# A change to a kernel

A Trainium2 kernel in Tile. Each change is traced through the code before it is run; then its result is given, and at the end why.

## The inputs

From the reference program:

~~~python
D_MODEL = 1024
BATCH = 1
SEQ = 512
DEPTH = 2
ATT_HEADS = 8
ATT_KV_HEADS = 2
HEAD_DIM = 64
IDX_HEADS = 8
IDX_DIM = 64
TOPK_MAX = 256
Q_BLOCK = 128
ROPE_THETA = 10000.0
RWKV_HEADS = 4
RWKV_HEAD = 64
RWKV_DECAY_LORA = 32
RWKV_A_LORA = 32
RWKV_MV_LORA = 32
RWKV_GATE_LORA = 64
RWKV_GN_EPS = 64e-5
GDN_HEADS = 4
GDN_HEAD = 64
GDN_CONV = 4
GDN_CHUNK = 64
D_FF = 2816
NORM_EPS = 1e-6
ATT_W = ATT_HEADS * HEAD_DIM
KV_W = ATT_KV_HEADS * HEAD_DIM
RWKV_W = RWKV_HEADS * RWKV_HEAD
GDN_W = GDN_HEADS * GDN_HEAD
MIX_W = ATT_W + RWKV_W + GDN_W
ATT_SPLITS = (ATT_W, KV_W, KV_W, IDX_HEADS * IDX_DIM, IDX_DIM, IDX_HEADS)
RWKV_SPLITS = (RWKV_W, RWKV_W, RWKV_W, RWKV_DECAY_LORA, RWKV_A_LORA, RWKV_GATE_LORA)
GDN_SPLITS = (GDN_W, GDN_W, GDN_W, GDN_W, GDN_HEADS, GDN_HEADS)
RWKV_IN = sum(RWKV_SPLITS)
GROUP_SPLITS = (sum(ATT_SPLITS), RWKV_IN, sum(GDN_SPLITS))
IN_W = sum(GROUP_SPLITS)
GRID_W = 64
CTX_LEN = 256
N_EVEN = (DEPTH + 1) // 2
N_ODD = DEPTH // 2
def setup_inputs(seed=0):
    out = dict(first_inputs(seed))
    for name, value in second_inputs(seed + 1).items():
        if name != "x":
            out[name + "_2"] = value
    return out
def setup_inputs(seed=0):
    import zlib
    import numpy as np
    out = dict(_drawn_inputs(seed))
    spreads = {}
    factors = {'att_q_norm': 8.0,
     'att_k_norm': 8.0,
     'rwkv_a0': 3.08,
     'rwkv_gn_w': 5.625,
     'rwkv_gn_b': 5.206,
     'rwkv_v0': 8.0,
     'rwkv_v_down': 7.233,
     'rwkv_v_up': 7.099,
     'gdn_o_norm': 4.679,
     'ctx_2': 6.401,
     'ada_b_2': 2.751,
     'norm1_g_2': 2.783,
     'norm2_g_2': 4.311,
     'q_norm_g_2': 8.0,
     'kv_norm_g_2': 8.0,
     'q_gain_2': 8.0,
     'k_gain_2': 8.0}
    for name, (base, spread) in spreads.items():
        noise = np.random.default_rng([zlib.crc32(name.encode()), seed]).standard_normal(out[name].shape)
        drawn = base * np.exp(spread * noise) if base else spread * noise
        out[name] = __import__('jax').numpy.asarray(drawn.astype(out[name].dtype))
    for name, factor in factors.items():
        out[name] = (out[name] * factor).astype(out[name].dtype)
    return out
~~~

## The kernel

This version passes the check below. Parts that the changes do not touch are left out, as marked.

~~~python
from contextlib import ExitStack, contextmanager
import math
import numpy as np
import concourse.bass as bass
import concourse.tile as tile
from concourse import mybir
from concourse._compat import with_exitstack
F32 = mybir.dt.float32
F32R = mybir.dt.float32r
I32 = mybir.dt.int32
BF16 = mybir.dt.bfloat16
AF = mybir.ActivationFunctionType
ALU = mybir.AluOpType
AX = mybir.AxisListType
D = 1024
T = 512
F = 2816
KD = D // 128
NF = F // 128
SL = 1024
EPS = 1e-6
# ... lines 22 to 25 left out
BANKS = {"pj": 2, "c": 2, "a": 2, "x": 2}
def _const_table():
    i = np.arange(128)
    same = (i[:, None] // 64) == (i[None, :] // 64)
# ... lines 30 to 39 left out
    p2 = np.arange(T)
# ... lines 41 to 76 left out
def bc(ap, shape):
    return ap.to_broadcast(shape)
class Net:
    def __init__(self, ctx, tc, cst):
        self.ctx, self.tc, self.nc = ctx, tc, tc.nc
        nc = self.nc
        self.xp = ctx.enter_context(tc.tile_pool(name="xp", bufs=1))
        self.sm = ctx.enter_context(tc.tile_pool(name="sm", bufs=2))
        self.fp = ctx.enter_context(tc.tile_pool(name="fp", bufs=1))
        self.wraw = ctx.enter_context(tc.tile_pool(name="wraw", bufs=3))
        self.whi = ctx.enter_context(tc.tile_pool(name="whi", bufs=2))
        self.wlo = ctx.enter_context(tc.tile_pool(name="wlo", bufs=2))
        self.ps = ctx.enter_context(tc.tile_pool(name="ps", bufs=1, space=bass.MemoryType.PSUM))
        self.dr = ctx.enter_context(tc.tile_pool(name="dr", bufs=1, space=bass.MemoryType.DRAM))
        self.cst = self.xp.tile([128, _CN], F32, name="cst")
        self.reset = self.xp.tile([128, T], BF16, name="reset")
        nc.gpsimd.memset(self.reset, 1.0)
        nc.gpsimd.memset(self.reset[:, 0:T:64], 0.0)
        self.uid = 0
        self.tags = ["cag"[i % 3] for i in range(33)] + ["c", "a"] * 5 + ["g"]
        self.tag = "w"
        self.base = 0
        self.next = {}
    def phase(self):
        self.base += 400000
        self.next = {}
        self.tc.cur_priority = self.base
    @contextmanager
    def stream(self, tag, level):
        old, pri = self.tag, self.tc.cur_priority
        key = (tag, level)
        self.tag, self.tc.cur_priority = tag, self.next.get(key, self.base + int(level * 40000))
        yield
        self.next[key] = self.tc.cur_priority
        self.tag, self.tc.cur_priority = old, pri
    def c(self, name):
        o, n = _CO[name]
        return self.cst[:, o:o + n]
    def f(self, name="f", dt=F32, tag=None):
        tag = tag or self.tag
        return self.fp.tile([128, T], dt, tag=tag, name=name, bufs=BUFS[tag])
    def bank(self, name="bank", tag=None):
        tag = tag or {"w": "pj", "g": "x"}.get(self.tag, self.tag)
        return self.ps.tile([128, 512], F32, tag=tag, name=name, bufs=BANKS[tag])
    def s(self, shape, name, bufs=2):
        return self.sm.tile(shape, F32, tag=f"{self.tag}_{name}", name=name, bufs=bufs)
    def slab(self, src, k, n):
        nc = self.nc
        raw = self.wraw.tile([128, SL], F32, tag="wraw", name="wraw")
        hi = self.whi.tile([128, SL], F32R, tag="whi", name="whi")
        lo = self.wlo.tile([128, SL], F32R, tag="wlo", name="wlo")
        nc.sync.dma_start(out=raw[:, :k * n].rearrange("p (k n) -> p k n", k=k), in_=src)
        nc.scalar.copy(out=hi[:, :k * n], in_=raw[:, :k * n])
# ... lines 130 to 137 left out
    def split(self, src, hi, lo):
        self.nc.scalar.copy(out=hi, in_=src)
        self.nc.vector.tensor_sub(out=lo, in0=src, in1=hi.bitcast(F32))
    def rsqrt(self, src, n, eps):
        nc = self.nc
        v, y, t = self.s([128, n], f"rsv{n}"), self.s([128, n], f"rsy{n}"), self.s([128, n], f"rst{n}")
        nc.vector.tensor_scalar(out=v, in0=src, scalar1=eps, scalar2=None, op0=ALU.add)
        nc.vector.tensor_scalar(out=y.bitcast(I32), in0=v.bitcast(I32), scalar1=-0.5, scalar2=float(0x5f3759df),
                                op0=ALU.mult, op1=ALU.add)
        for _ in range(3):
            nc.vector.tensor_mul(out=t, in0=y, in1=y)
# ... lines 149 to 155 stand in the diff
            hi.append(self.f(f"xh{k}", F32R, "xs"))
            lo.append(self.f(f"xl{k}", F32R, "xs"))
# ... lines 158 to 167 stand in the diff
            nc.tensor.matmul(b[:, 2 * t:2 * t + 2], lhsT=acc[:, t * 128:(t + 1) * 128], rhs=self.c(ones),
                             start=(t == 0), stop=(t == nt - 1))
        rc = self.rsqrt(b[:, 0:2 * nt:2], nt, eps)
        b = self.bank("rb", tag)
# ... lines 172 to 177 stand in the diff
    def sumsq(self, xs, w=T):
        nc = self.nc
        acc = None
        for x in xs:
            sq = self.f("sq")
            nc.scalar.activation(out=sq[:, :w], in_=x, func=AF.Square)
            if acc is not None:
                nc.vector.tensor_add(out=sq[:, :w], in0=acc[:, :w], in1=sq[:, :w])
            acc = sq
# ... lines 187 to 205 stand in the diff
        xh, xl, r = xs
        hh, hl = [], []
        for f0 in range(0, NF, 2):
            tags = ("pj", "pj", "c", "c") if f0 % 4 == 0 else ("a", "a", "x", "x")
            pb = [[self.bank("pg", tags[2 * i + j]) for j in range(2)] for i in range(2)]
            for k0 in range(0, KD, 4):
                for j, w in enumerate((wg, wu)):
                    wh, wl = self.slab(w[k0 * 128:(k0 + 4) * 128, f0 * 128:(f0 + 2) * 128].rearrange("(k p) n -> p k n", p=128), 4, 256)
                    for i in range(2):
                        c = slice(i * 128, (i + 1) * 128)
                        for k in range(4):
                            self.mm3(pb[i][j], wh[:, k, c], wl[:, k, c], xh[k0 + k], xl[k0 + k], k0 + k == 0, k0 + k == KD - 1)
            for i in range(2):
                t1, t2 = self.f("t1"), self.f("t2")
                if r is not None:
                    nc.vector.tensor_mul(out=t1, in0=pb[i][0], in1=r)
                    nc.scalar.activation(out=t1, in_=t1, func=AF.Silu)
                    nc.vector.tensor_mul(out=t2, in0=pb[i][1], in1=r)
                    nc.vector.tensor_mul(out=t2, in0=t1, in1=t2)
                else:
                    nc.scalar.activation(out=t1, in_=pb[i][0], func=AF.Silu)
                    nc.vector.tensor_mul(out=t2, in0=pb[i][1], in1=t1)
                for l in (hh, hl):
                    l.append(self.f("h", F32R, self.tags[len(hh) + len(hl)]))
                self.split(t2, hh[-1], hl[-1])
        self.down(x, hh, hl, wd, list(range(NF)), scale)
    def down(self, x, hh, hl, w, order, scale, first="a"):
        nc = self.nc
        nk = len(order)
        for half in range(2):
            pb = [self.bank(f"pd{d}", t) for d, t in enumerate(("a", "a", "x", "x") if (half == 0) == (first == "a") else ("pj", "pj", "c", "c"))]
            for i0 in range(0, nk, 2):
                f0 = order[i0]
                wh, wl = self.slab(w[f0 * 128:(f0 + 2) * 128, half * 512:(half + 1) * 512]
                                   .rearrange("(k p) n -> p k n", p=128), 2, 512)
                for k, d in [(k, d) for k in range(2) for d in range(4)] if i0 < nk - 2 else [(k, d) for d in range(4) for k in range(2)]:
                    c = slice(d * 128, (d + 1) * 128)
                    self.mm3(pb[d], wh[:, k, c], wl[:, k, c], hh[f0 + k], hl[f0 + k], i0 + k == 0, i0 + k == nk - 1)
            for d in range(4):
                dd = half * 4 + d
                sc = scale if isinstance(scale, float) else scale[:, dd:dd + 1]
# ... lines 247 to 253 stand in the diff
        self.sm = net.sm
        (self.xh, self.xl, self.r), self.rc = net.split_x(x, self.p("mix_norm"))
        xd = n.dr.tile([128, KD, T], F32, name=f"xd{l}")
        for k in range(KD):
            nc.sync.dma_start(out=xd[:, k], in_=x[k])
        self.lp = net.xp.tile([128, 256], F32, tag="lp", name="lp")
        nc.scalar.dma_start(out=self.lp, in_=lup)
        if l:
            self.v_down, self.v_up = v_down, v_up
        self.kr = []
        self.y, self.yh, self.yl = [None] * 8, [None] * 8, [None] * 8
        chain = lambda tag="c", level=0: n.stream(tag, level)
        def go(part, tag="c", level=0):
            with n.stream(tag, level):
# ... lines 268 to 278 stand in the diff
            for t in range(1, 4):
                self.index(t)
        go(r0)
        go(r1, "a")
        go(at, "g", 1)
        with chain():
            self.gdn_in()
        go(g0)
        go(r0)
        go(at, "g", 1)
        go(g1, "a")
        go(r1, "a")
        go(g0)
        go(g1, "a")
        go(fill, "w", 4)
        with chain("g", 1):
            self.att(0, "x", "x")
            self.att(1, "x", "x")
        go(g0)
        go(g1, "a")
        go(fill, "w", 4)
        with chain("g", 1):
            self.att(2, "x", "pj")
        go(fill, "w", 4)
# ... lines 303 to 309 stand in the diff
                n.split(self.y[i], self.yh[i], self.yl[i])
        x[:] = [n.f("x", tag="x") for _ in range(KD)]
        with n.stream("w", 5):
            for k in range(KD):
                nc.sync.dma_start(out=x[k], in_=xd[:, k])
            net.down(x, self.yh, self.yl, w_out, [4, 5, 6, 7, 0, 1, 2, 3], 1.0, "p")
    def p(self, name, j=None):
        o, n = _PO[name]
        return self.par[:, o:o + n] if j is None else self.par[:, o + j:o + j + 1]
    def proj_fm(self, c0, n=128):
        with self.n.stream("w", 2):
            wh, wl = self.n.slab(self.w_in[:, c0:c0 + n].rearrange("(k p) n -> p k n", p=128), KD, n)
            b = self.n.bank("pf")
            for k in range(KD):
                self.n.mm3(b[:n], wh[:, k], wl[:, k], self.xh[k], self.xl[k], k == 0, k == KD - 1)
            P = self.n.f("pz")
            self.nc.vector.tensor_mul(out=P[:n], in0=b[:n], in1=self.r[:n])
        return P
    def proj_tm(self, c0, evac, tiles=range(4)):
        with self.n.stream("w", 2):
            bs = [self.n.bank("pt") for _ in range(2)]
            for kh in range(2):
                wh, wl = self.n.slab(self.w_in[kh * 512:(kh + 1) * 512, c0:c0 + 256].rearrange("(k p) n -> p k n", p=128), 4, 256)
                for j, t in enumerate(tiles):
                    o = bs[j // 2][:, (j % 2) * 256:(j % 2 + 1) * 256]
                    for k in range(4):
                        kk = kh * 4 + k
                        ts = slice(t * 128, (t + 1) * 128)
# ... lines 338 to 346 left out
        self.nc.tensor.transpose(out, in_, self.n.c("ident")[:in_.shape[0], :in_.shape[0]])
# ... lines 348 to 354 left out
        nc.scalar.copy(out=self.xt, in_=b[:, :320].rearrange("p (t c) -> p t c", t=4))
# ... lines 356 to 377 left out
    def stack_q(self, x):
# ... lines 379 to 383 left out
        for e in range(2):
            q = self.n.f("qs", F32R)
            src = b[e * 64:(e + 1) * 64]
# ... lines 387 to 390 left out
    def proj_q(self, c0, tiles=range(4)):
# ... lines 392 to 396 left out
    def index_in(self):
        nc, n = self.nc, self.n
        sm = self.sm
        cd = n.c("cosd").rearrange("p (t c) -> p t c", t=4)
        sd = n.c("sind").rearrange("p (t c) -> p t c", t=4)
        ki2 = n.f("ki2").rearrange("p (t a c) -> p t a c", t=4, a=2)
        for t in range(4):
            self.rope(self.xt[:, t, 0:64], cd[:, t], sd[:, t], 1, ki2[:, t, 0:1, :])
            nc.gpsimd.tensor_copy(out=ki2[:, t, 1, :], in_=ki2[:, t, 0, :])
        b = n.bank("kiT")
        for t in range(4):
            self.tr(b[:, t * 128:(t + 1) * 128], ki2[:, t].rearrange("p a c -> p (a c)"))
        self.kih, self.kil = n.f("kih", F32R), n.f("kil", F32R)
        n.split(b, self.kih, self.kil)
        ws, self.wabs, self.wsgn = [n.s([128, 4, 8], f"ws{j}", 1) for j in range(3)]
        nc.vector.tensor_scalar(out=ws, in0=self.xt[:, :, 64:72], scalar1=8 ** -0.5 * 64 ** -0.5, scalar2=None, op0=ALU.mult)
        nc.vector.scalar_tensor_tensor(out=self.wabs, in0=ws, scalar=-1.0, in1=ws, op0=ALU.mult, op1=ALU.max)
        nc.vector.tensor_scalar(out=self.wsgn, in0=ws, scalar1=0.0, scalar2=2.0, op0=ALU.is_ge, op1=ALU.mult)
        nc.vector.tensor_scalar(out=self.wsgn, in0=self.wsgn, scalar1=-1.0, scalar2=None, op0=ALU.add)
        self.qi = self.proj_q(80, range(1, 4))
        self.cd, self.sd = cd, sd
        mk = n.xp.tile([128, 1152], BF16, tag="px", name="msk")
        self.msk = [n.c("cm"), mk[:, 0:256], mk[:, 256:640], mk[:, 640:1152]]
    def index(self, t):
# ... lines 421 to 424 left out
        acc = n.f("acc")
# ... lines 426 to 440 left out
    def att_in(self):
        nc, n, sm = self.nc, self.n, self.sm
# ... lines 443 to 475 left out
        self.qsc = n.s([128, 32], "qsc", 1)
        nc.vector.tensor_scalar(out=self.qsc, in0=qrs, scalar1=0.125, scalar2=None, op0=ALU.mult)
        self.o = []
    def att_out(self):
        n = self.n
        for i in range(4):
            self.yh[i], self.yl[i] = n.f(f"yh{i}", F32R, "xs"), n.f(f"yl{i}", F32R, "xs")
            for t in range(4):
                ts = slice(t * 128, (t + 1) * 128)
                n.split(self.o[t][:, i * 128:(i + 1) * 128], self.yh[i][:, ts], self.yl[i][:, ts])
    def att(self, t, sb, pb):
        nc, n, sm = self.nc, self.n, self.sm
# ... lines 488 to 490 left out
        mx, nb, se, ri = [n.s([128, 8], f"sx{j}") for j in range(4)]
        o = n.bank("o", "x")
        qsc = self.qsc
        for g in range(2):
            p = [n.f("p", tag="x") for _ in range(4)]
            dg = [n.sm.tile([128, 128], F32, tag="dg", name="dg", bufs=4) for _ in range(4)]
            for r in range(4):
# ... lines 498 to 504 left out
                hs = slice(h, h + 1)
                nc.vector.scalar_tensor_tensor(out=nb[:, hs], in0=mx[:, hs], scalar=-1.0, in1=qsc[:, c], op0=ALU.mult, op1=ALU.mult)
                nc.scalar.activation(out=p[r][:, :w], in_=p[r][:, :w], func=AF.Exp, bias=nb[:, hs],
                                     scale=qsc[:, c], accum_out=se[:, hs])
                nc.vector.reciprocal(out=ri[:, hs], in_=se[:, hs])
                nc.scalar.activation(out=dg[r], in_=n.c("ident"), func=AF.Copy, scale=ri[:, hs])
            for s in range(t + 1):
# ... lines 512 to 515 left out
                pT = n.f("pT", tag="x")
# ... lines 517 to 523 left out
        nc.scalar.copy(out=self.o[t], in_=o)
    def half(self, name):
        return [self.n.f(name).rearrange("p (i c) -> p i c", i=4) for _ in range(2)]
    def core(self, G, R, KH, RT, PC, extra=None, beta=None):
        nc, n, sm = self.nc, self.n, self.sm
# ... lines 529 to 535 left out
        for th in range(2):
# ... lines 537 to 543 left out
        for s in range(15):
            a, m = 15 - s, s + 1
            tt = t16[:, :a * m].rearrange("p (r c) -> p r c", r=a)
# ... lines 547 to 553 left out
        xs = [xs2[:, a * 128:(a + 1) * 128].rearrange("p (i c) -> p i c", i=8) for a in range(2)]
# ... lines 555 to 564 left out
        for th in range(2):
# ... lines 566 to 578 left out
        for _ in range(3):
# ... lines 580 to 595 left out
        for th, u, e in blocks:
# ... lines 597 to 602 left out
        for th in range(2):
# ... lines 604 to 626 left out
        for th, u, e in blocks:
# ... lines 628 to 646 left out
        self.nc.scalar.copy(out=w.rearrange("p (i c) -> p i c", i=8), in_=bc(y.rearrange("p (i o) -> p i o", o=1), [128, 8, 64]))
# ... lines 648 to 658 left out
        P = self.proj_fm(c0)
# ... lines 660 to 669 left out
        lo = self.lo = n.f("lo", tag="w")
# ... lines 671 to 700 left out
    def rwkv(self, hp):
# ... lines 702 to 711 left out
        cs = n.f("cs")
# ... lines 713 to 735 left out
        for th in range(2):
            nc.vector.scalar_tensor_tensor(out=AR[th][:, :, 0, :], in0=hv(kkn, th), scalar=-1.0, in1=hv(e1, th), op0=ALU.mult, op1=ALU.mult)
            nc.vector.tensor_mul(out=AR[th][:, :, 1, :], in0=hv(r, th), in1=hv(e3, th))
        be, ka = n.f("be"), n.f("ka")
# ... lines 740 to 753 left out
        for th in range(2):
            nc.scalar.copy(out=R[th][:, :, 0:64], in_=b8[:, th * 4:th * 4 + 4])
        BH, KH, V = [n.f(nm).rearrange("p (i c) -> p i c", i=8) for nm in ("BH", "KH", "V")]
        nc.scalar.copy(out=BH, in_=self.to_tm(bh))
        nc.scalar.copy(out=KH, in_=self.to_tm(kh))
        nc.scalar.copy(out=V, in_=self.to_tm(v))
        mask = n.cst[:, _CO["strict"][0]:_CO["strict"][0] + 256]
        m2 = bc(mask.rearrange("p (o c) -> p o c", o=1), [128, 2, 256])
# ... lines 762 to 771 left out
        for th in range(2):
            within(be, GB[th], th)
        YE = n.f("YE")
        for th in range(2):
# ... lines 776 to 788 left out
        for th in range(2):
# ... lines 790 to 795 left out
        nc.scalar.copy(out=y, in_=b)
# ... lines 797 to 806 left out
    def conv(self, c0, j, name):
        nc = self.nc
        P = self.proj_fm(c0)
# ... lines 810 to 818 left out
    def gdn_in(self):
        nc, n, sm = self.nc, self.n, self.sm
# ... lines 821 to 843 left out
    def gdn(self, hp):
        nc, n, sm, c0, g, eg = self.nc, self.n, self.sm, self.c0g, self.gg, self.eg
        hs = slice(2 * hp, 2 * hp + 2)
# ... lines 847 to 854 left out
        for src in (k, q):
# ... lines 856 to 869 left out
        for j, (src, sc) in enumerate(((k, rk), (q, rq))):
# ... lines 871 to 880 left out
        for th in range(2):
            nc.vector.tensor_mul(out=R[th][:, :, 0:64], in0=b[:, th * 4:th * 4 + 4], in1=w8(kgs[:, th * 4:th * 4 + 4]))
        b = self.to_tm(v)
        for th in range(2):
# ... lines 885 to 887 left out
        for th in range(2):
# ... lines 889 to 893 left out
            for e in range(2):
# ... lines 895 to 904 left out
                b2 = n.bank("G")
# ... lines 906 to 910 left out
        nc.scalar.copy(out=w.rearrange("p (t e c) -> p t e c", t=4, e=2),
                              in_=bc(g[:, :, hs].rearrange("p t (e o) -> p t e o", o=1), [128, 4, 2, 64]))
# ... lines 913 to 919 left out
        nc.scalar.copy(out=y, in_=bY)
# ... lines 921 to 926 left out
class Block2:
    def __init__(self, net, par):
        self.n, self.tc, self.nc, self.par = net, net.tc, net.nc, par
        self.sm = net.sm
        self.tr = lambda out, in_: self.nc.tensor.transpose(out, in_, net.c("ident")[:in_.shape[0], :in_.shape[0]])
    def p(self, name):
        o, n = _QO[name]
        return self.par[:, o:o + n]
    def ada(self, w, l):
        nc, n = self.nc, self.n
        if l == 0:
            self.act = n.xp.tile([128, 8, 32], F32, name="act")
            nc.gpsimd.memset(self.act, 0.0)
            nc.scalar.activation(out=self.act[:, :, 0:2], in_=self.p("cc").rearrange("p (k c) -> p k c", c=2), func=AF.Silu)
# ... lines 941 to 947 stand in the diff
                raw = [n.wraw.tile([128, SL], F32, tag="wraw", name="wraw") for _ in range(2)]
                for i in range(2):
                    nc.sync.dma_start(out=raw[i], in_=w[l, k * 128:(k + 1) * 128, q * 2048 + i * 1024:q * 2048 + (i + 1) * 1024])
# ... lines 951 to 960 stand in the diff
            for c in range(2):
# ... lines 962 to 967 stand in the diff
            nc.vector.scalar_tensor_tensor(out=G[:, i], in0=m[:, c, j * 8:(j + 1) * 8], scalar=1.0, in1=self.p(f"{nm}{l}"),
                                           op0=ALU.add, op1=ALU.mult)
        self.G.append(G)
    def mv(self, l, j, c=0):
        return self.mod[l][:, c, j * 8:(j + 1) * 8]
    def proj(self, w, c0, m, hi, lo, width=T):
        n = self.n
        wh, wl = n.slab(w[:, c0:c0 + m].rearrange("(k p) n -> p k n", p=128), KD, m)
        b = n.bank("pf", "pj")
        for k in range(KD):
            n.mm3(b[:m, :width], wh[:, k], wl[:, k], hi[k], lo[k], k == 0, k == KD - 1)
        return b
    def gained(self, xs, g, w):
        nc, n = self.nc, self.n
        hs, ls = [], []
# ... lines 983 to 991 left out
    def latent_kv(self, w_in, hi, lo, w, pe):
        nc, n = self.nc, self.n
        per = T // w
        ckv = [n.f("ckv")] if per == 2 else [n.f("ckv") for _ in range(2)]
        ckv = [ckv[j // per][:, (j % per) * w:(j % per + 1) * w] for j in range(2)]
        for j in range(2):
            nc.scalar.copy(out=ckv[j], in_=self.proj(w_in, 384 + j * 128, 128, hi, lo, w)[:, :w])
        b = self.proj(w_in, 640, 32, hi, lo, w)
        t = n.f("pef")
        nc.scalar.copy(out=t[:32, :w], in_=b[:32, :w])
        b = n.bank("peT")
        for i in range(w // 128):
            self.tr(b[:, i * 32:(i + 1) * 32], t[:32, i * 128:(i + 1) * 128])
        nc.scalar.copy(out=pe, in_=b[:, 0:w // 4].rearrange("p (t c) -> p t c", c=32))
        rc, _ = n.rms(n.sumsq(ckv, w), "okv", w // 128, EPS)
        return self.gained(ckv, self.p("kv_norm_g"), w), rc
    def conv(self, w_in, hh, hl, j):
        nc, n = self.nc, self.n
        gate, P, t = n.f("gate"), n.f("cz"), n.f("cv", tag="g")
        nc.scalar.copy(out=gate, in_=self.proj(w_in, 672 + j * 128, 128, hh, hl))
        nc.scalar.copy(out=P, in_=self.proj(w_in, 672 + 512 + j * 128, 128, hh, hl))
        nc.vector.tensor_mul(out=P, in0=self.proj(w_in, 672 + 1024 + j * 128, 128, hh, hl), in1=P)
        cw = self.p("conv_w")
        nc.scalar.activation(out=t, in_=P, func=AF.Copy, scale=cw[:, 4 + j:5 + j])
        for i, to, fr in ((0, slice(1, T), slice(0, T - 1)), (2, slice(0, T - 1), slice(1, T))):
            nc.vector.scalar_tensor_tensor(out=t[:, to], in0=P[:, fr], scalar=cw[:, i * 4 + j:i * 4 + j + 1], in1=t[:, to],
# ... lines 1018 to 1048 stand in the diff
        conv = lambda j: self.conv(w_in, hh, hl, j)
        ys = []
        with n.stream("a", 0):
            cq = [n.f("cq") for _ in range(3)]
            for j in range(3):
                nc.scalar.copy(out=cq[j], in_=self.proj(w_in, j * 128, 128, hh, hl))
            qrc, _ = n.rms(n.sumsq(cq), "oq", 4, EPS)
            qh, ql = self.gained(cq, self.p("q_norm_g"), T)
# ... lines 1057 to 1062 stand in the diff
            nc.vector.tensor_mul(out=gg, in0=qg[:, 0:64], in1=kg[:, 0:64])
            w2 = lambda m: bc(m.rearrange("p (o c) -> p o c", o=1), [128, 4, m.shape[1]])
            q = [[n.f("q96")[:, 0:384].rearrange("p (t h c) -> p t h c", t=2, h=2) for _ in range(2)] for _ in range(4)]
            qss = n.s([128, 32], "qss2", 1)
            for hp in range(4):
                wh, wl = n.slab(w_uq[:, hp * 192:(hp + 1) * 192].rearrange("(k p) n -> p k n", p=128), 3, 192)
                for th in range(2):
                    b = n.bank("q96")
                    for tt in range(2):
                        ts = slice((2 * th + tt) * 128, (2 * th + tt + 1) * 128)
                        o = b[:, tt * 192:(tt + 1) * 192]
                        for k in range(3):
                            nc.tensor.matmul(o, lhsT=qh[k][:, ts], rhs=wh[:, k], start=(tt + k == 0), stop=False)
                            nc.tensor.matmul(o, lhsT=qh[k][:, ts], rhs=wl[:, k], start=False, stop=False)
                            nc.tensor.matmul(o, lhsT=ql[k][:, ts], rhs=wh[:, k], start=False, stop=(tt + k == 3))
                    Q = q[hp][th]
                    for tt in range(2):
                        t = 2 * th + tt
                        nc.scalar.activation(out=Q[:, tt], in_=b[:, tt * 192:(tt + 1) * 192].rearrange("p (h c) -> p h c", h=2),
                                             func=AF.Copy, scale=qrc[:, t:t + 1])
                    sq = n.f("sq96")[:, 0:384]
                    Q4 = Q.rearrange("p t h c -> p (t h) c")
                    nc.scalar.activation(out=sq, in_=Q.rearrange("p t h c -> p (t h c)"), func=AF.Square, scale=96 ** -0.5)
                    nc.vector.tensor_reduce(out=qss[:, hp * 8 + th * 4:hp * 8 + th * 4 + 4], in_=sq.rearrange("p (h c) -> p h c", c=96),
# ... lines 1087 to 1094 stand in the diff
            sq = n.f("pesq")[:, :192].rearrange("p (t c) -> p t c", t=6)
# ... lines 1096 to 1104 stand in the diff
                wh, wl = n.slab(w_ukv[:, half * 512:(half + 1) * 512].rearrange("(k p) n -> p k n", p=128), 2, 512)
                for t in range(6):
                    (lh, ll), ts = lat[t // 4], slice((t % 4) * 128, (t % 4 + 1) * 128)
                    b = n.bank("kv")
                    for k in range(2):
                        nc.tensor.matmul(b, lhsT=lh[k][:, ts], rhs=wh[:, k], start=(k == 0), stop=False)
                        nc.tensor.matmul(b, lhsT=lh[k][:, ts], rhs=wl[:, k], start=False, stop=False)
                        nc.tensor.matmul(b, lhsT=ll[k][:, ts], rhs=wh[:, k], start=False, stop=(k == 1))
                    b3 = b.rearrange("p (h a c) -> p h a c", h=4, a=2)
                    for a, d in enumerate((kn, V)):
                        nc.scalar.activation(out=d[t][:, half * 4:half * 4 + 4], in_=b3[:, :, a], func=AF.Copy,
                                             scale=krc[t // 4][:, t % 4:t % 4 + 1])
            for t in range(6):
                sq = n.f("ksq").rearrange("p (h c) -> p h c", h=8)
                nc.scalar.activation(out=sq, in_=kn[t], func=AF.Square, scale=96 ** -0.5)
# ... lines 1120 to 1131 left out
        def keys(hp):
            Qs, Ks = [], []
# ... lines 1134 to 1140 left out
            for th in range(3):
                k2.append(n.f("k2", tag="c")[:, 0:384].rearrange("p (t h c) -> p t h c", t=2, h=2))
                for tt in range(2):
                    t = 2 * th + tt
                    rs = krs[:, t, 2 * hp:2 * hp + 2].rearrange("p (h o) -> p h o", o=1)
                    nc.vector.tensor_mul(out=k2[th][:, tt, :, 0:64], in0=kn[t][:, 2 * hp:2 * hp + 2], in1=bc(rs, [128, 2, 64]))
                    nc.gpsimd.tensor_mul(out=k2[th][:, tt, :, 64:96], in0=bc(per[:, t:t + 1], [128, 2, 32]), in1=bc(rs, [128, 2, 32]))
            for e in range(2):
# ... lines 1149 to 1151 left out
                Ks.append((n.f("Kh", F32R)[:96], n.f("Kl", F32R)[:96]))
                n.split(b[:96], *Ks[e])
            b = n.bank("kT", "x")
            for e in range(2):
                for t in range(2):
                    self.tr(b[:96, (2 * e + t) * 128:(2 * e + t + 1) * 128], k2[2][:, t, e])
            Kc = (n.f("Kh", F32R)[:96], n.f("Kl", F32R)[:96])
            n.split(b[:96], *Kc)
            return Qs, [[Ks[e], tuple(k[:, e * 256:(e + 1) * 256] for k in Kc)] for e in range(2)]
# ... lines 1161 to 1170 stand in the diff
                    nc.tensor.matmul(b[:, :w], lhsT=Qh[:, ts], rhs=Kh, start=True, stop=False)
# ... lines 1172 to 1196 stand in the diff
                for e in range(2):
                    nc.tensor.matmul(o[e * 64:(e + 1) * 64, 0:128], lhsT=V[s][:, 2 * hp + e], rhs=pT[e][s // 4][:, (s % 4) * 128:(s % 4 + 1) * 128],
                                     start=(s == 0), stop=(s == 5))
            n.split(o[:, 0:128], yh[hp][:, ts], yl[hp][:, ts])
        with n.stream("a", 1):
            sets = [keys(0)]
            for hp in range(4):
                yh[hp], yl[hp] = n.f("yh", F32R, "xs"), n.f("yl", F32R, "xs")
                for t in range(4):
                    attend(hp, *sets[hp], t)
                    if t == 0 and hp < 3:
                        with n.stream("ga"[hp % 2], 1):
                            sets.append(keys(hp + 1))
        x[:] = [n.f("x", tag="x") for _ in range(KD)]
        with n.stream("w", 4):
# ... lines 1212 to 1214 left out
    def fourier(self, x, cd, ct, w_f):
        nc, n = self.nc, self.n
        hh, hl, _ = n.split_mod(x, self.G[1][:, 0], self.mv(1, 0))
        dh, dl = n.slab(cd.rearrange("(k p) n -> p k n", p=128), 2, 512)
        A = []
        for g in range(4):
            for t in range(4):
                ts = slice(t * 128, (t + 1) * 128)
# ... lines 1223 to 1232 left out
        for half in range(2):
            banks = [n.bank("f2", tg) for tg in (("pj", "pj", "c", "c") if half == 0 else ("a", "a", "x", "x"))]
            for a in range(2):
                for k0 in range(0, 4, 2):
                    wh, wl = n.slab(ct[a, k0 * 128:(k0 + 2) * 128].rearrange("(k p) n -> p k n", p=128), 2, 512)
                    for k in range(2):
                        t = k0 + k
                        for i in range(4):
                            d = half * 4 + i
                            g, cs = d // 2, slice(a * 256 + (d % 2) * 128, a * 256 + (d % 2 + 1) * 128)
# ... lines 1243 to 1246 left out
                            nc.tensor.matmul(banks[i], lhsT=al[:, cs], rhs=wh[:, k], start=False, stop=e)
            for i in range(4):
                d = half * 4 + i
                Fh[d], Fl[d] = n.f("Fh", F32R, "xs"), n.f("Fl", F32R, "xs")
                n.split(banks[i], Fh[d], Fl[d])
        n.down(x, Fh, Fl, w_f, list(range(KD)), self.mv(1, 2), "p")
    def ffn(self, x, l, w1, w3, w2):
        n = self.n
        n.ffn(x, n.split_mod(x, self.G[l][:, 1], self.mv(l, 3)), w1, w3, w2, self.mv(l, 5))
@with_exitstack
def kernel_body(ctx: ExitStack, tc: tile.TileContext, a: dict, out: bass.AP):
    nc = tc.nc
    n = Net(ctx, tc, a["cst"])
    par2 = n.xp.tile([128, _QN], F32, name="par2")
    x = [n.f("x", tag="x") for _ in range(KD)]
# ... lines 1262 to 1270 stand in the diff
    b2 = Block2(n, par2)
# ... lines 1272 to 1285 stand in the diff
    b2.fourier(x, a["cd"], a["ct"], a["w_fourier"])
    n.phase()
    b2.ffn(x, 1, a["ffn_w1"][1], a["ffn_w3"][1], a["ffn_w2"][1])
    for k in range(KD):
        nc.sync.dma_start(out=out[:, k], in_=x[k])
def _layout(i):
    fm = lambda v: np.ascontiguousarray(np.asarray(v).reshape(-1, 128).T)
    row = lambda v: np.broadcast_to(np.asarray(v).reshape(1, -1), (128, np.asarray(v).size))
    xT = lambda v: np.ascontiguousarray(np.asarray(v)[0].T.reshape(KD, 128, -1).transpose(1, 0, 2))
    par = []
    for l in range(2):
        d = {"ffn_norm0": fm(i["ffn_norm"][l, 0]), "ffn_norm1": fm(i["ffn_norm"][l, 1]), "mix_norm": fm(i["mix_norm"][l]),
# ... lines 1298 to 1302 left out
        par.append(np.concatenate([d[k] for k, _ in _PF], 1))
# ... lines 1304 to 1306 left out
    lup = np.concatenate([np.asarray(i[f"rwkv_{nm}"]) for nm in ("w_up", "a_up", "g_up")], 1)
# ... lines 1308 to 1339 left out
~~~

## The check

Each version is built for the chip and then run in the instruction-level simulator with its race detector on. The run must end, and the outputs must be finite and agree with the reference within bounds. A version can fail by a data race, a semaphore race, a deadlock, NaN or inf, wrong values, a read of memory that it has not written, or a refusal by the build. The simulator fills memory that was never written with NaN and refuses most reads of bytes that still belong to an earlier tile. Tile gives a tile its slot at its first write; tiles of one tag take their slots in the order in which the code first writes them, while other ready work may be reordered; a deadlock over slots is found when the kernel is built.

## Change 1, to the kernel above

~~~diff
--- before.py
+++ after.py
@@ -149,7 +149,7 @@
             nc.vector.scalar_tensor_tensor(out=t, in0=t, scalar=-0.5, in1=v, op0=ALU.mult, op1=ALU.mult)
             nc.vector.scalar_tensor_tensor(out=y, in0=t, scalar=1.5, in1=y, op0=ALU.add, op1=ALU.mult)
         return y
-    def split_x(self, x, g):
+    def split_x(self, x, g, level=0.002):
         nc = self.nc
         hi, lo = [], []
         for k in range(KD):
@@ -158,10 +158,10 @@
             nc.scalar.activation(out=hi[k], in_=x[k], func=AF.Copy, scale=g[:, k:k + 1])
             nc.vector.scalar_tensor_tensor(out=lo[k], in0=x[k], scalar=g[:, k:k + 1], in1=hi[k].bitcast(F32),
                                            op0=ALU.mult, op1=ALU.subtract)
-        with self.stream("w", 0.002):
+        with self.stream("w", level):
             rc, r = self.rms(self.sumsq(x), "od", 4, EPS, "a")
         return (hi, lo, r), rc
-    def rms(self, acc, ones, nt, eps, tag=None):
+    def rms(self, acc, ones, nt, eps, tag=None, copy=True):
         nc = self.nc
         b = self.bank("ssq", tag)
         for t in range(nt):
@@ -172,6 +172,8 @@
         for t in range(nt):
             nc.tensor.matmul(b[:, t * 128:(t + 1) * 128], lhsT=bc(rc[:, t:t + 1], [128, 128]), rhs=self.c("ident"),
                              start=(t == 0), stop=(t == nt - 1))
+        if not copy:
+            return rc, b
         r = self.xp.tile([128, T], F32, tag="rstd", name="rstd", bufs=1)
         nc.vector.tensor_copy(out=r[:, :nt * 128], in_=b[:, :nt * 128])
         return rc, r
@@ -187,19 +189,20 @@
         return acc
     def split_mod(self, x, G, sh, w=T, tag="xs"):
         nc = self.nc
-        _, r = self.rms(self.sumsq(x, w), "od", w // 128, EPS)
+        _, r = self.rms(self.sumsq(x, w), "od", w // 128, EPS, copy=False)
         per = T // w
         hi, lo = [], []
         for k in range(KD):
             if k % per == 0:
                 th, tl = self.f("xh", F32R, tag), self.f("xl", F32R, tag)
             cs = slice((k % per) * w, (k % per + 1) * w)
+            hi.append(th[:, cs])
+            lo.append(tl[:, cs])
             h = self.f("hm")
             nc.vector.tensor_mul(out=h[:, :w], in0=x[k], in1=r[:, :w])
-            nc.scalar.activation(out=h[:, :w], in_=h[:, :w], func=AF.Identity, scale=G[:, k:k + 1], bias=sh[:, k:k + 1])
-            hi.append(th[:, cs])
-            lo.append(tl[:, cs])
-            self.split(h[:, :w], hi[k], lo[k])
+            for o in (hi[k], h[:, :w]):
+                nc.scalar.activation(out=o, in_=h[:, :w], func=AF.Identity, scale=G[:, k:k + 1], bias=sh[:, k:k + 1])
+            nc.vector.tensor_sub(out=lo[k], in0=h[:, :w], in1=hi[k].bitcast(F32))
         return hi, lo, None
     def ffn(self, x, xs, wg, wu, wd, scale):
         nc = self.nc
@@ -247,7 +250,7 @@
                 nc.vector.scalar_tensor_tensor(out=x[dd], in0=pb[d], scalar=sc, in1=x[dd],
                                                op0=ALU.mult, op1=ALU.add)
 class Mix:
-    def __init__(self, net, l, x, par, w_in, lup, v_down, v_up, w_out, vfirst, fill):
+    def __init__(self, net, l, x, par, w_in, lup, v_down, v_up, w_out, vfirst, fill, ctx):
         self.n, self.tc, self.nc = net, net.tc, net.nc
         self.l, self.x, self.par, self.w_in, self.vfirst = l, x, par, w_in, vfirst
         nc, n = self.nc, net
@@ -268,11 +271,11 @@
                 next(part, None)
         r0, r1, g0, g1, at = self.rwkv(0), self.rwkv(1), self.gdn(0), self.gdn(1), self.att_in()
         self.misc()
+        with chain("x", 1):
+            self.index_in()
         with chain():
             self.rwkv_in()
             self.kr.append(self.rwkv_kr(0))
-        with chain("x", 1):
-            self.index_in()
         with chain("a"):
             self.kr.append(self.rwkv_kr(1))
         with chain("x", 1):
@@ -303,7 +306,9 @@
         with chain("g", 1):
             self.att(3, "x", "pj")
             self.att_out()
+        go(ctx, "w", 4)
         go(fill, "w", 4)
+        go(ctx, "w", 4)
         with n.stream("c", 1):
             for i in (4, 5, 6, 7):
                 self.yh[i], self.yl[i] = n.f("yh", F32R), n.f("yl", F32R)
@@ -941,7 +946,6 @@
             self.mod, self.G = [], []
         m = n.xp.tile([128, 2, 48], F32, name=f"mod{l}")
         o = self.p(f"ada_b{l}")
-        ts = []
         for q in range(3):
             b = n.bank("ada")
             for k in range(KD):
@@ -951,10 +955,8 @@
                 for g in (0, 2, 1, 3):
                     nc.tensor.matmul(b[g * 32:(g + 1) * 32], lhsT=self.act[:, k], rhs=raw[g // 2][:, (g % 2) * 512:(g % 2 + 1) * 512],
                                      start=(k == 0), stop=(k == KD - 1))
-            ts.append(n.f("adt"))
-            nc.scalar.copy(out=ts[q], in_=b)
-            yield
-        for q, t in enumerate(ts):
+            t = n.f("adt")
+            nc.scalar.copy(out=t, in_=b)
             b = n.bank("adT")
             for i in range(4):
                 self.tr(b[:, i * 128:(i + 1) * 128], t[:, i * 128:(i + 1) * 128])
@@ -962,6 +964,7 @@
                 j = slice(q * 16, (q + 1) * 16)
                 v = lambda a: a.rearrange("p (g i) -> p g i", g=4)
                 nc.vector.tensor_add(out=v(m[:, c, j]), in0=b.rearrange("p (i g r) -> p g i r", i=4, g=4)[:, :, :, c], in1=v(o[:, j]))
+            yield
         self.mod.append(m)
         G = n.xp.tile([128, 3, 8], F32, name=f"G{l}")
         for i, (c, j, nm) in enumerate(((0, 1, "norm1_g"), (0, 4, "norm2_g"), (1, 1, "norm1_g"))):
@@ -1018,31 +1021,39 @@
                                            op0=ALU.mult, op1=ALU.add)
         nc.vector.tensor_mul(out=t, in0=t, in1=gate)
         return t
-    def rope32(self, dst, src, t, nh):
+    def rope32(self, x, t):
         nc, n = self.nc, self.n
-        cos2 = n.c("cos2").rearrange("p (t c) -> p t c", t=4)
-        sin2 = n.c("sin2").rearrange("p (t c) -> p t c", t=4)
-        u = n.s([128, nh, 2, 2, 8], f"ru{nh}")
-        s5 = src.rearrange("p h (a b c) -> p h a b c", a=2, b=2)
-        sn = sin2[:, t].rearrange("p (o a b c) -> p o a b c", o=1, a=2, b=2)
-        for a in range(2):
-            for b in range(2):
-                nc.vector.tensor_mul(out=u[:, :, a, b], in0=s5[:, :, a, 1 - b], in1=bc(sn[:, :, a, b], [128, nh, 8]))
-        nc.vector.tensor_mul(out=dst, in0=src, in1=bc(cos2[:, t:t + 1], [128, nh, 32]))
-        nc.vector.tensor_add(out=dst, in0=dst, in1=u.rearrange("p h a b c -> p h (a b c)"))
-    def mla(self, x, ctx, w_in, w_uq, w_ukv, w_o):
+        nt, nh = x.shape[1], x.shape[2]
+        cos2 = n.c("cos2").rearrange("p (t o c) -> p t o c", t=4, o=1)[:, t:t + nt]
+        sin2 = n.c("sin2").rearrange("p (t o c) -> p t o c", t=4, o=1)[:, t:t + nt]
+        u = n.f("ru", tag="w")[:, :nt * nh * 32].rearrange("p (t h c) -> p t h c", t=nt, h=nh)
+        for a in range(4):
+            o, s = slice(a * 8, a * 8 + 8), slice((a ^ 1) * 8, (a ^ 1) * 8 + 8)
+            nc.vector.tensor_mul(out=u[:, :, :, o], in0=x[:, :, :, s], in1=bc(sin2[:, :, :, o], [128, nt, nh, 8]))
+        nc.vector.tensor_mul(out=x, in0=x, in1=bc(cos2, [128, nt, nh, 32]))
+        nc.vector.tensor_add(out=x, in0=x, in1=u)
+    def context(self, ctx, w_in):
+        nc, n = self.nc, self.n
+        self.cpe, self.crc = n.xp.tile([128, 2, 32], F32, name="cpe"), n.xp.tile([128, 2], F32, name="crc")
+        self.clat = n.dr.tile([2, 128, T], F32, name="clat")
+        ct = [n.f("ctx", tag="xs") for _ in range(4)]
+        for k in range(4):
+            nc.sync.dma_start(out=ct[k].rearrange("p (k c) -> p k c", k=2), in_=ctx[:, 2 * k:2 * k + 2])
+        ch, cl, _ = n.split_mod([ct[k // 2][:, (k % 2) * 256:(k % 2 + 1) * 256] for k in range(KD)], self.G[0][:, 2], self.mv(0, 0, 1), 256)
+        yield
+        (hs, ls), rc = self.latent_kv(w_in, ch, cl, 256, self.cpe)
+        nc.vector.tensor_copy(out=self.crc, in_=rc)
+        for i, t in enumerate((hs, ls)):
+            nc.sync.dma_start(out=self.clat[i, :, 0:256], in_=t[0].bitcast(F32))
+            nc.sync.dma_start(out=self.clat[i, :, 256:512], in_=t[1].bitcast(F32))
+    def mla(self, x, w_in, w_uq, w_ukv, w_o):
         nc, n, sm = self.nc, self.n, self.sm
         G, mv = self.G[0], self.mv
         xd = n.dr.tile([128, KD, T], F32, name="xd2")
         px = n.xp.tile([128, 12, 32], F32, tag="px", name="px")
         pe, per = px[:, 0:6], px[:, 6:12]
-        lat, krc = [None] * 2, [None] * 2
-        with n.stream("c", 0):
-            ct = [n.f("ctx") for _ in range(4)]
-            for k in range(4):
-                nc.sync.dma_start(out=ct[k].rearrange("p (k c) -> p k c", k=2), in_=ctx[:, 2 * k:2 * k + 2])
-            ch, cl, _ = n.split_mod([ct[k // 2][:, (k % 2) * 256:(k % 2 + 1) * 256] for k in range(KD)], G[:, 2], mv(0, 0, 1), 256, "c")
-            lat[1], krc[1] = self.latent_kv(w_in, ch, cl, 256, pe[:, 4:6])
+        lat, krc = [None] * 2, [None, self.crc]
+        nc.gpsimd.tensor_copy(out=pe[:, 4:6], in_=self.cpe)
         hh, hl, _ = n.split_mod(x, G[:, 0], mv(0, 0))
         for k in range(KD):
             nc.sync.dma_start(out=xd[:, k], in_=x[k])
@@ -1057,6 +1068,12 @@
             lat[0], krc[0] = self.latent_kv(w_in, hh, hl, T, pe[:, 0:4])
         with n.stream("w", 3):
             ys.append(conv(0))
+        with n.stream("c", 0):
+            lat[1] = []
+            for i in range(2):
+                t = n.f("clat", F32R)
+                nc.sync.dma_start(out=t.bitcast(F32), in_=self.clat[i])
+                lat[1].append([t[:, j * 256:(j + 1) * 256] for j in range(2)])
         with n.stream("c", 0):
             qg, kg = self.p("q_gain"), self.p("k_gain")
             gg = sm.tile([128, 64], F32, name="gg2", bufs=1)
@@ -1087,8 +1104,7 @@
                                             axis=AX.X, op=ALU.add)
                     nc.vector.tensor_mul(out=Q4[:, :, 0:64], in0=Q4[:, :, 0:64], in1=w2(gg))
                     nc.vector.tensor_mul(out=Q4[:, :, 64:96], in0=Q4[:, :, 64:96], in1=w2(qg[:, 64:96]))
-                    for tt in range(2):
-                        self.rope32(Q[:, tt, :, 64:96], Q[:, tt, :, 64:96], 2 * th + tt, 2)
+                    self.rope32(Q[:, :, :, 64:96], 2 * th)
             qsc = n.s([128, 32], "qsc2", 1)
             nc.vector.tensor_scalar(out=qsc, in0=n.rsqrt(qss, 32, EPS), scalar1=96 ** -0.5, scalar2=None, op0=ALU.mult)
             pess = n.s([128, 6], "pess", 1)
@@ -1096,9 +1112,8 @@
             nc.scalar.activation(out=sq, in_=pe, func=AF.Square, scale=96 ** -0.5)
             nc.vector.tensor_reduce(out=pess, in_=sq, axis=AX.X, op=ALU.add)
             nc.vector.tensor_mul(out=pe, in0=pe, in1=bc(kg[:, 64:96].rearrange("p (o c) -> p o c", o=1), [128, 6, 32]))
-            for t in range(4):
-                self.rope32(per[:, t:t + 1], pe[:, t:t + 1], t, 1)
-            nc.vector.tensor_copy(out=per[:, 4:6], in_=pe[:, 4:6])
+            nc.vector.tensor_copy(out=per, in_=pe)
+            self.rope32(per[:, 0:4].rearrange("p t (o c) -> p t o c", o=1), 0)
             kn, V = [[n.f(nm, tag=tg).rearrange("p (h c) -> p h c", h=8) for _ in range(6)] for nm, tg in (("kn", "c"), ("V", "x"))]
             kss = n.s([128, 48], "kss2", 1)
             for half in range(2):
@@ -1161,10 +1176,12 @@
         def attend(hp, Qs, Ks, t):
             ts = slice(t * 128, (t + 1) * 128)
             pT = [[None] * 2 for _ in range(2)]
+            pb = n.f("p2", tag="c")
+            c = qsc[:, hp * 8 + t * 2:hp * 8 + t * 2 + 2]
             for e in range(2):
-                (Qh, Ql), tag = Qs[e], "ac"[e]
-                m, se = n.s([128, 4], f"m2{e}"), n.s([128, 4], f"se2{e}")
-                bs = []
+                (Qh, Ql), tag, ce = Qs[e], "ac"[e], c[:, e:e + 1]
+                m, f = n.s([128, 5], f"m2{e}"), n.s([128, 6], f"se2{e}")
+                ps = []
                 for s, w in enumerate((T, 256)):
                     Kh, Kl = Ks[e][s]
                     b = n.bank("s2", tag)
@@ -1172,25 +1189,28 @@
                     nc.tensor.matmul(b[:, :w], lhsT=Qh[:, ts], rhs=Kl, start=False, stop=False)
                     nc.tensor.matmul(b[:, :w], lhsT=Ql[:, ts], rhs=Kh, start=False, stop=True)
                     nc.vector.tensor_reduce(out=m[:, s:s + 1], in_=b[:, :w], axis=AX.X, op=ALU.max)
-                    bs.append(b)
-                c = qsc[:, hp * 8 + t * 2 + e:hp * 8 + t * 2 + e + 1]
-                nc.vector.tensor_max(out=m[:, 2:3], in0=m[:, 0:1], in1=m[:, 1:2])
-                nc.vector.scalar_tensor_tensor(out=m[:, 3:4], in0=m[:, 2:3], scalar=-1.0, in1=c, op0=ALU.mult, op1=ALU.mult)
-                ps = []
+                    nc.vector.scalar_tensor_tensor(out=m[:, 2 + s:3 + s], in0=m[:, s:s + 1], scalar=-1.0, in1=ce, op0=ALU.mult, op1=ALU.mult)
+                    p = pb[:, e * 256:(e + 1) * 256] if s else n.f("p2", tag="w")
+                    nc.scalar.activation(out=p[:, :w], in_=b[:, :w], func=AF.Exp, bias=m[:, 2 + s:3 + s], scale=ce, accum_out=f[:, s:s + 1])
+                    ps.append(p)
+                nc.vector.tensor_max(out=m[:, 4:5], in0=m[:, 0:1], in1=m[:, 1:2])
+                nc.vector.tensor_scalar(out=m[:, 0:2], in0=m[:, 0:2], scalar1=m[:, 4:5], scalar2=None, op0=ALU.subtract)
+                nc.scalar.activation(out=m[:, 0:2], in_=m[:, 0:2], func=AF.Exp, scale=ce)
+                nc.vector.tensor_mul(out=f[:, 2:4], in0=f[:, 0:2], in1=m[:, 0:2])
+                nc.vector.tensor_add(out=f[:, 4:5], in0=f[:, 2:3], in1=f[:, 3:4])
+                nc.vector.reciprocal(out=f[:, 5:6], in_=f[:, 4:5])
+                nc.vector.tensor_scalar(out=m[:, 0:2], in0=m[:, 0:2], scalar1=f[:, 5:6], scalar2=None, op0=ALU.mult)
                 for s, w in enumerate((T, 256)):
-                    p = n.f("p2", tag="w")
-                    nc.scalar.activation(out=p[:, :w], in_=bs[s][:, :w], func=AF.Exp, bias=m[:, 3:4], scale=c, accum_out=se[:, s:s + 1])
-                    ps.append(p)
-                nc.vector.tensor_add(out=se[:, 2:3], in0=se[:, 0:1], in1=se[:, 1:2])
-                nc.vector.reciprocal(out=se[:, 3:4], in_=se[:, 2:3])
-                dg = n.sm.tile([128, 128], F32, tag="dg", name="dg", bufs=4)
-                nc.vector.tensor_scalar(out=dg, in0=n.c("ident"), scalar1=se[:, 3:4], scalar2=None, op0=ALU.mult)
-                for s, w in enumerate((T, 256)):
+                    dg = n.sm.tile([128, 128], F32, tag="dg", name="dg", bufs=4)
+                    if s:
+                        nc.vector.tensor_scalar(out=dg, in0=n.c("ident"), scalar1=m[:, s:s + 1], scalar2=None, op0=ALU.mult)
+                    else:
+                        nc.scalar.activation(out=dg, in_=n.c("ident"), func=AF.Copy, scale=m[:, s:s + 1])
                     b = n.bank("pT2", "pj")
                     for i in range(w // 128):
                         nc.tensor.matmul(b[:, i * 128:(i + 1) * 128], lhsT=ps[s][:, i * 128:(i + 1) * 128], rhs=dg,
                                          start=(i == 0), stop=(i == w // 128 - 1))
-                    pT[e][s] = n.f("pT2", tag="c")
+                    pT[e][s] = n.f("pT2", tag="a")
                     (nc.scalar.copy if s else nc.vector.tensor_copy)(out=pT[e][s][:, :w], in_=b[:, :w])
             o = n.bank("o2", "x")
             for s in range(6):
@@ -1262,9 +1282,13 @@
     pars = [n.sm.tile([128, _PN], F32, name=f"par{l}", bufs=1) for l in range(2)]
     nc.sync.dma_start(out=x[0], in_=a["xT"][:, 0])
     nc.sync.dma_start(out=pars[0], in_=a["par"][0])
-    for k in range(1, KD):
+    n.phase()
+    for k in range(1, 4):
         nc.sync.dma_start(out=x[k], in_=a["xT"][:, k])
-    with n.stream("w", 0.002):
+    with n.stream("w", 0.0015):
+        for k in range(4, KD):
+            nc.sync.dma_start(out=x[k], in_=a["xT"][:, k])
+    with n.stream("w", 0.003):
         for t, s in ((n.cst, a["cst"]), (pars[1], a["par"][1]), (par2, a["par2"])):
             nc.sync.dma_start(out=t, in_=s)
     vf = [n.dr.tile([128, T], F32, name=f"vf{hp}") for hp in range(2)]
@@ -1272,14 +1296,15 @@
     for l in range(2):
         par = pars[l]
         P = lambda nm: par[:, _PO[nm][0]:_PO[nm][0] + 8]
+        if l:
+            n.phase()
+        n.ffn(x, n.split_x(x, P("ffn_norm0"), 0.002 if l else .006)[0], a["ffn_w_gate"][l, 0], a["ffn_w_up"][l, 0], a["ffn_w_down"][l, 0], 0.5)
         n.phase()
-        n.ffn(x, n.split_x(x, P("ffn_norm0"))[0], a["ffn_w_gate"][l, 0], a["ffn_w_up"][l, 0], a["ffn_w_down"][l, 0], 0.5)
-        n.phase()
-        Mix(n, l, x, par, a["w_in"][l], a["lup"][l], a["v_down"], a["v_up"], a["w_out"][l], vf, b2.ada(a["ada_w"], l))
+        Mix(n, l, x, par, a["w_in"][l], a["lup"][l], a["v_down"], a["v_up"], a["w_out"][l], vf, b2.ada(a["ada_w"], l), b2.context(a["ctxT"], a["w_in_2"]) if l else iter(()))
         n.phase()
         n.ffn(x, n.split_x(x, P("ffn_norm1"))[0], a["ffn_w_gate"][l, 1], a["ffn_w_up"][l, 1], a["ffn_w_down"][l, 1], 0.5)
     n.phase()
-    b2.mla(x, a["ctxT"], a["w_in_2"], a["w_uq"], a["w_ukv"], a["w_o"])
+    b2.mla(x, a["w_in_2"], a["w_uq"], a["w_ukv"], a["w_o"])
     n.phase()
     b2.ffn(x, 0, a["ffn_w1"][0], a["ffn_w3"][0], a["ffn_w2"][0])
     n.phase()
~~~

### Trace

1. The hunks in order.
   - `split_x` takes a priority `level`. `rms` takes `copy` and, with `copy=False`, returns the PSUM bank "rb".
   - `split_mod` reads that bank directly and writes `hi[k]` by activation.
   - `Mix.__init__` takes `ctx`. `index_in` moves ahead of `rwkv_in`. `go(ctx)` is added twice, around the last `go(fill)`.
   - `ada` transposes each q inside the loop and yields after it.
   - `rope32` is batched over t, with `u` in tag "w".
   - `context` is new: tiles `cpe` and `crc`, DRAM `clat`, four "xs" tiles, eight more from `split_mod`. `mla` reads them back into two "c" tiles.
   - `attend`: one maximum per key segment, `pb` in "c", `pT2` in "a", widths 5 and 6 for `m` and `f`.
   - `kernel_body`: phases and load priorities, and the new arguments.

2. `split_mod`. Is `tensor_mul(out=h, in0=x[k], in1=r)` legal with `r` in PSUM? The Trainium skill's PSUM page allows a VectorE instruction one PSUM tensor input; `x[k]` is SBUF, so it is. For w=256, nt=2 and the matmuls fill columns 0..255, exactly what `r[:, :w]` reads. The bank is "pj" in stream "w"; it is held for eight multiplies that need no further bank, so no bank cycle arises.

3. The loop `for o in (hi[k], h[:, :w])`. The first activation reads the unscaled `h` and writes rounded `hi`. The second reads the same `h` and overwrites it. Reversing them would apply the gain twice; this order does not. Then `lo = h - hi`, the former split. The appends precede the use of `hi[k]`.

4. `ada`. The visible `go(fill, "w", 4)` calls number four. The generator yields at q=0,1,2, so the fourth call appends `mod` and `G`. Each q writes columns q*16..q*16+15 as before. The count closes.

5. `context`. It runs only for l=1, with `self.G[0]` and `self.mod[0]` made during l=0. `go(ctx)` twice gives one stop at `yield` and one end. For l=0, `iter(())` yields nothing, and the visible line is `next(part, None)`.

6. Does the `rms` inside `latent_kv` overwrite Mix's `self.r`? The tag "rstd" has `bufs=1`. The new tile waits for all readers of the old one; the printed reader `proj_fm` is called from parts written before the second `go(ctx)`. After it come only `split`, `down` and loads, none of which uses `self.r`. No reader waits on a later writer, so this closes.

7. "xs" slots. `BUFS` is left out, but Mix holds 8 `xh` and 8 `xl`, so at least 16. By `go(ctx)` the eight `yh`/`yl` of `att_out` are live until `down`, so at most 8 slots remain for 12 tiles. The first eight are ct0..ct3, th0, tl0, th1, tl1. At k=4, th2 and tl2 need two: ct0 is last read at k=1, ct1 at k=3. At k=6, th3 takes ct2, last read at k=5. Then tl3 needs ct3, which k=7 still reads.

8. Is that a deadlock? The subtraction of k=6 waits for the multiply of k=7, which stands later. That multiply needs `x[7]`, `r` and an "hm" slot in tag "w"; none depends on tl3. Tag "w" already held several `p2` tiles of one attend at once, so a second slot exists. First writes are ordered only within a tag, and other ready work may pass, so the multiply runs, ct3 is freed and tl3 gets its slot. Likely closed at 16 slots, with no spare.

9. The second half. `ckv` and temporaries use the current tag "w". The tag in `gained` is left out. `crc` copies `rc`, of shape [128,2] since nt=2. `cpe` receives `b[:, 0:64]` as [128,2,32]. The stores send `t[0]` and `t[1]` to columns 0..255 and 256..511 of `clat[i]`; the width of `t[0]` depends on the unseen `gained`, which receives w=256.

10. `clat` in `mla`. Each read fetches [128,512] fully written by the two stores, and Tile orders accesses to its DRAM tile. Both sides are viewed as F32, so SyncE performs no cast, which the Trainium skill's DMA page restricts to GpSimd. The bytes are values already rounded as F32R, so the matmul operands match. Whether a builder check asks that an F32R operand be produced by a compute instruction is not stated; that stays a risk. `lat[1]` is [hi pair, lo pair], matching `(lh, ll)` with slices 0..255 at t=4,5.

11. `rope32`. For Q: x is [128,2,2,32], cos sliced to [128,2,1,32]. Group a reads group a^1: 0↔1, 2↔3, the former (a,1-b) pairing. Operands have three free dimensions at most, and the skill's DVE page gives three 3-D patterns for this layout. `u` takes 128 columns. All four products read `x` before `x*cos` overwrites it. For `per`, the copy of `pe` fills all six entries first, then 0..3 are rotated; 4..5 stay as copied from the `cpe` rows. `cpe` is written in Mix, before `mla`.

12. `attend`. Per segment, p_s = exp(c·b − c·m_s), f_s its sum. Then m[:,0:2] becomes m_s − M, exponentiated with `scale=ce`, so at most 1 since c is a positive rsqrt times a constant. The total is f_0w_0+f_1w_1, and the reciprocal times w_s enters `dg` of segment s. This is the same softmax. The larger segment has w=1, so the denominator is not zero. Columns used: m 0..4, f 0..5, in widths 5 and 6; each is written before it is read.

13. Slots in `attend`. `pb` holds e=0 in columns 0..255 and e=1 in 256..511. For "a": the ffn list puts 16 of 44 live tiles in "a", so at least 16 slots. `keys(2)` keeps about ten there, and one attend adds four `pT2`, giving 14. The tiles of `keys(0)` are last read before hp=1 starts. "c" loses four tiles per attend and gains one. Lines of `keys` are left out, but its visible output fits.

14. `index_in` first. It reads `self.xt` and parameters; the printed lines take nothing from `rwkv_in`. `xt` is written in left-out code around `misc`, which precedes both. In `kernel_body`, all eight x loads, pars and `cst` are written in program order before their reads; the levels only change priority.

15. Weighing. No certain fault appears. The riskiest new access is tl3 in "xs" during `context`, closed by the later multiply being free to run. Less certain are the F32R reload through DMA and the unseen `gained`. The forecast is that the version passes.

Verdict before the run: it passes the check (chance of passing: 69 in 100).

### Result

The version passed the check.

## Why change 1 passed

A near version deadlocked:

~~~text
DeadlockException: Deadlock detected!
Tile sq_16161 (needed by I-16162, InstActivation from kernel.py::185) is waiting for a slot of tag 'w' of pool 'fp' (bufs=4); all of that tag's slots are held by adt_15242, adt_15707, adt_15931, sq_16159.
Tile whi_16341 (needed by I-16344, InstTensorCopy from kernel.py::129) is waiting for a slot of tag 'whi' (without tag= or offset=, a tile's tag is its name) of pool 'whi' (bufs=2); all of that tag's slots are held by whi_16277, whi_16309.
[cut]
~~~

From that version to this one:

~~~diff
--- before.py
+++ after.py
@@ -947,5 +947,4 @@
         m = n.xp.tile([128, 2, 48], F32, name=f"mod{l}")
         o = self.p(f"ada_b{l}")
-        ts = []
         for q in range(3):
             b = n.bank("ada")
@@ -957,8 +956,6 @@
                     nc.tensor.matmul(b[g * 32:(g + 1) * 32], lhsT=self.act[:, k], rhs=raw[g // 2][:, (g % 2) * 512:(g % 2 + 1) * 512],
                                      start=(k == 0), stop=(k == KD - 1))
-            ts.append(n.f("adt"))
-            nc.scalar.copy(out=ts[q], in_=b)
-            yield
-        for q, t in enumerate(ts):
+            t = n.f("adt")
+            nc.scalar.copy(out=t, in_=b)
             b = n.bank("adT")
             for i in range(4):
@@ -968,4 +965,5 @@
                 v = lambda a: a.rearrange("p (g i) -> p g i", g=4)
                 nc.vector.tensor_add(out=v(m[:, c, j]), in0=b.rearrange("p (i g r) -> p g i r", i=4, g=4)[:, :, :, c], in1=v(o[:, j]))
+            yield
         self.mod.append(m)
         G = n.xp.tile([128, 3, 8], F32, name=f"G{l}")
~~~

The easiest place to break was tag "w", which the message gives four slots. `sumsq` needs two of them at once: the running `acc` and the next `sq`. The near version parked three `adt` tiles in `ts` across the yields, until the fourth `go(fill, "w", 4)`. The first `go(ctx, "w", 4)` stands before that call, so three `adt` plus `sq_16159` filled the tag and `sq_16161` waited, as the message says.

The parked tiles are freed only by the transposes into `self.bank`-style "adT" banks of tag "pj". Those stand after the "ssq" and "rb" banks of the context's `rms`, also "pj". First writes of one tag keep code order, which the statement of the check gives. So "adT" likely waited for "ssq", "ssq" for the sum, and the sum for an `adt` slot. The list is cut, so this last link is likely.

Here `t = n.f("adt")` is copied, transposed and added before `yield`, so every reader of it stands before the context's code and no slot stays reserved for later code. Before change 1 the parked tiles did no harm because no context work stood between the third and fourth fill.

On a chip. No chip run of this version is shown, and a pass in the simulator leaves that open.

The trace in hindsight. The forecast was right, but the trace missed the main risk. Step 4 ("The count closes.") checked only yields and columns in `ada`; it never counted how long `adt` holds a "w" slot, and step 15 ranked the `tl3` slot first.

One detail is false: step 14 says that `xt` is written in left-out code, but the copy `nc.scalar.copy(out=self.xt, ...)` is printed; only the head of its method is left out.

Recounted: four fills; 12 "xs" tiles against at most eight spare slots; 16 of 44 tiles in "a"; 64 columns for `cpe`; 128 for `u`. The message's bufs=4 confirms step 8's second "hm" slot.

The pass settles, for the checker, the F32R reload and the width from `gained` (steps 9, 10). Steps 7, 9, 13 and 14 leaned on left-out lines: `BUFS`, `gained`, `keys`, the head of the method that writes `xt`.

To carry over. When a generator's work is interleaved with other code, count the pool slots its tiles hold across each yield, and check whether their last readers need a bank that stands behind the interleaved code in tag order.
